# A change to a kernel

A Trainium2 kernel in raw Bass. Each change is traced through the code before it is run; then its result is given, and at the end why.

## The inputs

From the reference program:

~~~python
D_MODEL = 1024
BATCH = 1
SEQ = 128
DEPTH = 1
DEC_BATCH = 1
DEC_SEQ = 1024
PAST_LEN = 256
GRID_W = 64
MIX_WIDTH = D_MODEL
HG_WIDTH = MIX_WIDTH // 2
HG_HEAD_DIM = 128
HG_HEADS = HG_WIDTH // HG_HEAD_DIM
ATT_WIDTH = MIX_WIDTH - HG_WIDTH
HEAD_DIM = 64
N_HEADS = ATT_WIDTH // HEAD_DIM
N_KV_HEADS = 2
KV_WIDTH = N_KV_HEADS * HEAD_DIM
IN_WIDTH = 5 * HG_WIDTH + ATT_WIDTH + 2 * KV_WIDTH
D_FF = 128 * ((8 * D_MODEL // 3 + 127) // 128)
CHUNK = 16
Q_BLOCK = 128
ROPE_THETA = 10000.0
N_MOD = 9
ALPHA = (2.0 * DEPTH) ** 0.25
BETA = (8.0 * DEPTH) ** -0.25
LN_EPS = 1e-6
RMS_EPS = 1e-6
f32 = jnp.float32
kernel_name = "hymba_hgrn2_gqa_macaron_deepnorm_prefix_dit_step"
_drawn_inputs = setup_inputs
def setup_inputs(seed: int = 0) -> dict:
    key = jax.random.key(seed)
    ks = jax.random.split(key, 24)
    nrm = lambda k, shape, scale: scale * jax.random.normal(k, shape, f32)
    d = D_MODEL
    col_scale = jnp.ones((IN_WIDTH,), f32)
    col_scale = col_scale.at[HG_WIDTH:2 * HG_WIDTH].set(BETA).at[IN_WIDTH - KV_WIDTH:].set(BETA)
    return {
        "x_prompt": nrm(ks[0], (BATCH, SEQ, d), 1.0),
        "x_sample": nrm(ks[1], (DEC_BATCH, DEC_SEQ, d), 1.0),
        "cache_k": nrm(ks[2], (DEC_BATCH, DEPTH, PAST_LEN, N_KV_HEADS, HEAD_DIM), 1.0),
        "cache_v": nrm(ks[3], (DEC_BATCH, DEPTH, PAST_LEN, N_KV_HEADS, HEAD_DIM), 0.5),
        "state_hgrn_fwd": nrm(ks[4], (DEC_BATCH, DEPTH, HG_HEADS, HG_HEAD_DIM, HG_HEAD_DIM), 0.5),
        "state_hgrn_bwd": nrm(ks[5], (DEC_BATCH, DEPTH, HG_HEADS, HG_HEAD_DIM, HG_HEAD_DIM), 0.5),
        "c": nrm(ks[6], (DEC_BATCH, d), 1.0),
        "c_ctx": nrm(ks[7], (d,), 1.0),
        "w_mod": nrm(ks[8], (DEPTH, d, N_MOD * d), 0.5 * d ** -0.5),
        "b_mod": nrm(ks[9], (DEPTH, N_MOD * d), 0.02),
        "w_ffn1_in": nrm(ks[10], (DEPTH, d, 2 * D_FF), BETA * d ** -0.5),
        "w_ffn1_out": nrm(ks[11], (DEPTH, D_FF, d), BETA * D_FF ** -0.5),
        "w_ffn2_in": nrm(ks[12], (DEPTH, d, 2 * D_FF), BETA * d ** -0.5),
        "w_ffn2_out": nrm(ks[13], (DEPTH, D_FF, d), BETA * D_FF ** -0.5),
        "w_in": nrm(ks[14], (DEPTH, d, IN_WIDTH), d ** -0.5) * col_scale,
        "w_out": nrm(ks[15], (DEPTH, MIX_WIDTH, d), BETA * MIX_WIDTH ** -0.5),
        "q_norm_g": 1.0 + nrm(ks[16], (DEPTH, HEAD_DIM), 0.05),
        "k_norm_g": 1.0 + nrm(ks[17], (DEPTH, HEAD_DIM), 0.05),
        "hg_norm_g": 1.0 + nrm(ks[18], (DEPTH, HG_WIDTH), 0.05),
        "lb_logits_fwd": nrm(ks[19], (DEPTH + 1, HG_WIDTH), 0.5),
        "lb_logits_bwd": nrm(ks[20], (DEPTH + 1, HG_WIDTH), 0.5),
        "ln_g": 1.0 + nrm(ks[21], (DEPTH, 3, d), 0.05),
        "ln_b": nrm(ks[22], (DEPTH, 3, d), 0.02),
    }
def setup_inputs(seed=0):
    import zlib
    import numpy as np
    out = dict(_drawn_inputs(seed))
    spreads = {}
    factors = {'cache_k': 8.0,
     'cache_v': 8.0,
     'state_hgrn_fwd': 8.0,
     'state_hgrn_bwd': 8.0,
     'w_ffn1_in': 3.286,
     'w_ffn1_out': 3.288,
     'w_ffn2_in': 3.384,
     'w_ffn2_out': 3.376,
     'q_norm_g': 8.0,
     'hg_norm_g': 8.0}
    for name, (base, spread) in spreads.items():
        noise = np.random.default_rng([zlib.crc32(name.encode()), seed]).standard_normal(out[name].shape)
        drawn = base * np.exp(spread * noise) if base else spread * noise
        out[name] = __import__('jax').numpy.asarray(drawn.astype(out[name].dtype))
    for name, factor in factors.items():
        out[name] = (out[name] * factor).astype(out[name].dtype)
    return out
~~~

## The kernel

This version passes the check below. Parts that the changes do not touch are left out, as marked.

~~~python
from contextlib import ExitStack
import numpy as np
import concourse.bass as bass
from concourse import mybir
ALU = mybir.AluOpType
ACT = mybir.ActivationFunctionType
F32 = mybir.dt.float32
F16 = mybir.dt.float16
F32R = mybir.dt.float32r
I32 = mybir.dt.int32
AX_X = mybir.AxisListType.X
P = 128
D = 1024
KT = D // P
N_LAT, N_CTX = 1024, 128
TOK = N_LAT + N_CTX
NT = TOK // P
CTX_T = N_LAT // P
CH = 384
NCH = TOK // CH
TPC = CH // P
FF = 2816
NB = FF // P
GB = 2
NG = NB // GB
HGW = 512
HGH = 4
NH, NKV, DH = 8, 2, 64
# ... lines 29 to 31 left out
GRID_W = 64
N_MOD = 9
ALPHA = 2.0 ** 0.25
EPS = 1e-6
# ... lines 36 to 38 left out
SCAN = 32
# ... lines 40 to 47 left out
    def __init__(self, nc, base):
        self.nc, self.at = nc, base
# ... lines 50 to 55 left out
class Chain:
    def __init__(self, eng, sem):
        self.eng, self.sem, self.n = eng, sem, 0
    def __call__(self, ins):
        self.n += 1
        ins.then_inc(self.sem, 1)
        self.eng.wait_ge(self.sem, self.n)
class LoopChain(Chain):
    def begin(self, i, per, before=0):
# ... lines 65 to 71 left out
def power_of_two(nc, link, bound, q, s):
    link(nc.vector.tensor_scalar(q.bitcast(I32), bound.bitcast(I32), EXPONENT, None, ALU.bitwise_and))
    link(nc.vector.tensor_scalar(q, q, TINY, FULL, ALU.max, ALU.mult))
    link(nc.vector.reciprocal(s, q))
def spread_max(nc, K, out, column):
    return nc.tensor.matmul(out, column.broadcast_to([P, P]), K.ident[:], start=True, stop=True)
def largest(nc, out, x):
    return nc.vector.tensor_reduce(out, x, AX_X, ALU.max, apply_absolute_value=True)
class Feed:
    def __init__(self, K, ctx, nc, tag, src, tmp, banks, scale_i, shift_i, chunks=((0, 3), (3, 6), (6, 9))):
        self.K, self.nc, self.src, self.tmp, self.banks = K, nc, src, tmp, banks
        self.scale_i, self.shift_i, self.chunks = scale_i, shift_i, chunks
        sem = lambda n: K.semaphore(f"{tag}_{n}")
        self.turned, self.affine, self.hi, self.lo = sem("turned"), sem("affine"), sem("feed_hi"), sem("feed_lo")
# ... lines 86 to 99 left out
        K, nc, nb = self.K, self.nc, len(self.banks)
# ... lines 101 to 114 left out
    def scale(self, act, chunks=None):
# ... lines 116 to 118 left out
        K, nc = self.K, self.nc
# ... lines 120 to 127 left out
class Norm:
    def __init__(self, K, ctx, nc, tag, place, ln_i, gate_i, res_src, out_dst, gB, bB, xo, before=None):
        self.K, self.nc, self.ln_i, self.gate_i = K, nc, ln_i, gate_i
        self.res_src, self.out_dst, self.gB, self.bB, self.xo = res_src, out_dst, gB, bB, xo
        sem = lambda n: K.semaphore(f"{tag}_{n}")
        self.gate = place(f"{tag}_gate_rows", [P, 2, D])
        self.xs = place(f"{tag}_residual", [P, D])
        self.before = before
        if before is not None:
            self.gR, self.bR = place(f"{tag}_residual_ln_g", [P, D]), place(f"{tag}_residual_ln_b", [P, D])
        self.st = place(f"{tag}_stats", [P, 2, 6])
        self.mv = place(f"{tag}_meanvar", [P, NT, 2])
        self.rs = place(f"{tag}_rstd", [P, NT])
        self.half = place(f"{tag}_minus_half", [P, 1])
        self.gates, self.rows = sem("gate_rows_loaded"), sem("ln_rows_loaded")
        self.res, self.res_used = sem("residual_loaded"), sem("residual_used")
        self.chain, self.bn, self.rstd, self.z = sem("norm_chain"), sem("bn_done"), sem("rstd_done"), sem("z_done")
        self.pool_chain, self.xo_done, self.stored = sem("pool_chain"), sem("xo_done"), sem("x_stored")
    def load(self, sp, affine_free):
        K = self.K
# ... lines 148 to 165 left out
    def start(self, dve):
        self.link = Chain(dve, self.chain)
        if self.before is not None:
            dve.wait_ge(self.gates, 64)
            for rows in (self.gR, self.bR):
                self.link(self.nc.vector.tensor_scalar(rows[:], rows[:], ALPHA, None, ALU.mult))
    def sums(self, dve, t, Y, src=None, freed=None, inv=None):
# ... lines 173 to 198 left out
    def unit(self, dve, t, Y):
        dve.wait_ge(self.bn, t + 1)
        dve.wait_ge(self.rstd, t + 1)
        nc = self.nc
        nc.vector.tensor_scalar(Y[:, t, :], Y[:, t, :], self.mv[:, t, 0:1], self.rs[:, t:t + 1],
                                ALU.subtract, ALU.mult).then_inc(self.z, 1)
        if t == 0:
            dve.wait_ge(self.rows, 32)
        else:
            dve.wait_ge(self.stored, 16 * t)
        dve.wait_ge(self.z, t + 1)
        self.link(nc.vector.tensor_tensor(self.xo, Y[:, t, :], self.gB, ALU.mult))
        nc.vector.tensor_tensor(self.xo, self.xo, self.bB, ALU.add).then_inc(self.xo_done, 1)
    def pool(self, gp):
        nc = self.nc
        link = Chain(gp, self.pool_chain)
        link(nc.gpsimd.memset(self.half[:], -0.5))
        def rstd(t):
            gp.wait_ge(self.bn, t + 1)
            link(nc.gpsimd.tensor_scalar(self.rs[:, t:t + 1], self.mv[:, t, 1:2], EPS, None, ALU.add))
            nc.gpsimd.tensor_tensor(self.rs[:, t:t + 1], self.rs[:, t:t + 1], self.half[:], ALU.pow).then_inc(self.rstd, 1)
        for t in range(NT):
            rstd(t)
class Modulation:
    ROWS = (2, 5, 8)
    ORDER = (2, 3, 4, 6, 7, 5, 8)
    STEPS = 2 * KT
    picks = 10
    def __init__(self, K, nc, place, banks):
        self.K, self.nc = K, nc
        sem = lambda n: K.semaphore(f"mod_{n}")
# ... lines 230 to 232 left out
        self.row = place("gate_row", [4, 512])
# ... lines 234 to 246 left out
        self.w_used, self.chain, self.mod_ok, self.x_in = (sem(n) for n in ("w_used", "chain", "mod_ok", "x_in"))
# ... lines 248 to 250 left out
        self.summed, self.row_copied, self.row_out, self.late_read, self.late_ok = (
            sem(n) for n in ("summed", "row_copied", "rows_stored", "late_columns_read", "late_scaled"))
        self.w_mod = K.w_mod[0].rearrange("(k p) n -> p k n", p=P)
    def load_parameters(self, sp):
        K, rows1, rows2 = self.K, self.rows1, self.rows2
# ... lines 256 to 293 left out
        nc, K = self.nc, self.K
        link = Chain(gp, self.picked)
# ... lines 296 to 305 left out
        nc, K = self.nc, self.K
# ... lines 307 to 326 left out
    def sum_up(self, pe, n):
# ... lines 328 to 330 left out
        if m in self.ROWS:
            half = int(m == 5)
# ... lines 333 to 335 left out
        else:
            at = 16 * (3, 4, 6, 7).index(m)
# ... lines 338 to 347 left out
        K = self.K
# ... lines 349 to 356 left out
    def group(self, i):
        return self.K.mod[:, i * KT:(i + 1) * KT, :]
# ... lines 359 to 361 left out
        nc, K = self.nc, self.K
        self.link = link = Chain(dve, self.chain)
# ... lines 364 to 372 left out
        nc, K, link, bounds = self.nc, self.K, self.link, self.bounds
# ... lines 374 to 385 left out
    def step(self, dve, n):
# ... lines 387 to 389 left out
        load = 4 * g + k // 2
# ... lines 391 to 408 left out
        nc, K, M, link, bounds, ncol = self.nc, self.K, self.K.mod, self.link, self.bounds, self.ncol
# ... lines 410 to 435 left out
        nc, K, link, bounds = self.nc, self.K, self.link, self.bounds
# ... lines 437 to 443 left out
class Projections:
    CHUNKS = ((0, 1), (1, 3), (3, 6), (6, 9))
    W, NP, NH10 = 256, 3, NH + NKV
    def __init__(self, K, nc, place, banks, ring_at, odd_at, out_at):
        self.K, self.nc = K, nc
        W, NP, NH10 = self.W, self.NP, self.NH10
        sem = lambda n: K.semaphore(f"qkv_{n}")
# ... lines 451 to 455 left out
        self.part = [fixed(f"ffn1_gated_{i}", [P, D], out_at + 4096 * i) for i in range(2)]
# ... lines 457 to 460 left out
        self.gate = place("ffn1_gate_rows", [P, 2, D])
        self.rmax, self.wmax, self.wq, self.ws, self.winv = (
            place(f"qkv_w_{n}", [P, NP]) for n in ("row_max", "max", "unit", "scale", "inverse"))
        self.st, self.mv, self.rs = place("ffn1_stats", [P, 2, 6]), place("ffn1_meanvar", [P, NT, 2]), place("ffn1_rstd", [P, NT])
        self.ss, self.half = place("qkv_square_sums", [P, NT, NH10]), place("minus_half", [P, NH10])
# ... lines 466 to 468 left out
        self.raw_in, self.w_max, self.w_spread, self.w_scale, self.w_hi, self.w_lo = (
            sem(n) for n in ("w_loaded", "w_max", "w_max_spread", "w_scaled", "w_hi", "w_lo"))
        self.gates, self.res, self.res_used = sem("gates_loaded"), [sem("residual_even"), sem("residual_odd")], sem("residual_used")
        self.chain, self.bn, self.rstd, self.z, self.stored = (
            sem(n) for n in ("chain", "bn_done", "norm_rstd", "z_done", "z_stored"))
        self.acc, self.left, self.consts, self.squared, self.summed, self.qk_rstd, self.roped, self.pchain, self.cached = (
            sem(n) for n in ("accumulated", "left_psum", "consts", "squared", "summed", "rstd", "roped", "pool_chain", "cache_stored"))
# ... lines 476 to 493 left out
    def store(self, sp, old_h_read):
        K = self.K
# ... lines 496 to 513 left out
        nc, K, feed, W = self.nc, self.K, self.feed, self.W
# ... lines 515 to 572 left out
        nc, K, W, feed = self.nc, self.K, self.W, self.feed
# ... lines 574 to 616 left out
        nc, link = self.nc, self.link
# ... lines 618 to 626 left out
    def start(self, dve):
        self.link = Chain(dve, self.chain)
    def bracket(self, dve, t):
        nc, Y = self.nc, self.K.Y
        if t == 0:
            dve.wait_ge(self.gates, 32)
        dve.wait_ge(self.res[t % 2], 16 * (t // 2 + 1))
        self.link(nc.vector.tensor_tensor(Y[:, t, :], Y[:, t, :], self.gate[:, int(t == CTX_T), :], ALU.mult))
        nc.vector.scalar_tensor_tensor(Y[:, t, :], self.xs[t % 2][:], ALPHA, Y[:, t, :], ALU.mult, ALU.add).then_inc(self.res_used, 1)
    def vector(self, dve, py, hq, y_ready, y_added, done):
        nc, K, Y, feed, link, NH10 = self.nc, self.K, self.K.Y, self.feed, self.link, self.NH10
        def gated(t):
            part, v = self.part[t % 2], int(t == CTX_T)
            for half in range(2):
                m, cols = 2 * t + half, slice(half * 512, (half + 1) * 512)
# ... lines 642 to 652 left out
        def unit(t):
            dve.wait_ge(self.bn, t + 1)
            dve.wait_ge(self.rstd, t + 1)
            nc.vector.tensor_scalar(Y[:, t, :], Y[:, t, :], self.mv[:, t, 0:1], self.rs[:, t:t + 1],
                                    ALU.subtract, ALU.mult).then_inc(self.z, 1)
# ... lines 658 to 660 left out
        def turned(t):
# ... lines 662 to 669 left out
            A, B = self.ra[:].rearrange("p (h d) -> p h d", d=DH), self.rb[:].rearrange("p (h c s e) -> p h c s e", h=NH10, c=2, s=2)
# ... lines 671 to 731 left out
    def pool(self, gp):
        nc = self.nc
        link = Chain(gp, self.pchain)
        link(nc.gpsimd.memset(self.half[:], -0.5))
        def norm_root(t):
            gp.wait_ge(self.bn, t + 1)
            link(nc.gpsimd.tensor_scalar(self.rs[:, t:t + 1], self.mv[:, t, 1:2], EPS, None, ALU.add))
            nc.gpsimd.tensor_tensor(self.rs[:, t:t + 1], self.rs[:, t:t + 1], self.half[:, 0:1], ALU.pow).then_inc(self.rstd, 1)
        def qk_root(t):
            gp.wait_ge(self.summed, t + 1)
            link(nc.gpsimd.tensor_scalar(self.ss[:, t, :], self.ss[:, t, :], 1.0 / DH, EPS, ALU.mult, ALU.add))
            nc.gpsimd.tensor_tensor(self.ss[:, t, :], self.ss[:, t, :], self.half[:], ALU.pow).then_inc(self.qk_rstd, 1)
        for t in range(5):
            norm_root(t)
        qk_root(0)
        norm_root(5)
        qk_root(1)
        norm_root(6)
        norm_root(7)
# ... lines 751 to 769 stand in the diff
        sa = [place(f"{tag}_silu_{i}", [P, CH]) for i in range(2)]
        rmax, wmax, wq, ws, winv = (place(f"{tag}_win_{n}", [P, 2]) for n in ("row_max", "max", "unit", "scale", "inverse"))
        omax, oq, os_ = (place(f"{tag}_wout_{n}", [P, GB]) for n in ("max", "unit", "scale"))
        hmax = place(f"{tag}_h_max", [P, GB, NCH])
# ... lines 774 to 786 stand in the diff
        w_max, w_spread, w_scale, in_hi, in_lo = (sem(n) for n in ("win_max", "win_max_spread", "win_scaled", "win_hi", "win_lo"))
        out_in = [sem("wout_loaded_even"), sem("wout_loaded_odd")]
        o_scale, out_hi, out_lo = sem("wout_scaled"), sem("wout_hi"), sem("wout_lo")
        au, silu, hprod, h_hi, h_lo = sem("au_ready"), sem("silu_done"), sem("h_done"), sem("h_hi"), sem("h_lo")
        h_max, h_spread, h_scale = sem("h_max"), sem("h_max_spread"), sem("h_scaled")
        y_ready, y_added, chain = sem("y_ready"), sem("y_added"), sem("chain")
# ... lines 793 to 795 left out
        UPG = GB * NCH
        HPG = 2 * NT
        @block.sync
        def _(sp):
            def load_in(blk, par):
                for s in range(2):
                    sp.dma_start(wraw[par][:, s], wi_v[:, s, :, bass.ds(blk * P, P)]).then_inc(raw_in[par], 16)
            def load_out(blk, par):
                sp.dma_start(oraw[par][:], wo_v[:, bass.ds(blk, 1), :]).then_inc(out_in[par], 16)
            def group(i):
                sp.wait_ge(in_lo, i * GB + 2)
                load_in(i * GB + 3, 1)
                sp.wait_ge(in_lo, i * GB + 3)
                load_in(i * GB + 4, 0)
                sp.wait_ge(out_lo, i * GB + GB)
                for b in range(GB):
                    load_out(i * GB + (GB + b), b)
# ... lines 813 to 816 left out
            def first_group(i):
                done = Modulation.STEPS * (i - 1)
# ... lines 819 to 835 left out
                sp.wait_ge(out_lo, i * GB + GB)
# ... lines 837 to 850 left out
            sp.wait_ge(in_lo, 1)
            load_in(2, 0)
            if mod:
                mod.load_base(sp, 0)
                mod.loaded = 0
                late(0)
                for i in range(NG - 2):
# ... lines 858 to 863 stand in the diff
            load_in(NB - 1, 1)
            sp.wait_ge(out_lo, NB - GB)
            for b in range(GB):
                load_out(NB - GB + b, b)
            if mod:
                sp.wait_ge(mod.row_out, 96)
                qkv.load_gates(sp)
# ... lines 871 to 886 stand in the diff
                        if piece is not None and k % 2 == 0:
                            piece(half * KT // 2 + k // 2)
                        for w, a in PASSES:
                            last = nc.tensor.matmul(bank[:, 0:CH], win[b][w][:, half, k, :],
                                                    K.A[a][:, k, c * CH:(c + 1) * CH],
                                                    start=(n == 0), stop=(n == 3 * KT - 1))
                            n += 1
                last.then_inc(au, 1)
            def spread_win(blk, par):
# ... lines 896 to 904 stand in the diff
                for t in range(NT):
                    down_tile(i, t, bank_free)
            def down_tile(i, t, bank_free=None):
                pe.wait_ge(h_lo, i * UPG + GB * (t // TPC + 1))
                for half in range(2):
# ... lines 910 to 912 left out
                    pe.wait_ge(y_added, i * HPG + m + 1)
                    n = 0
                    for b in range(GB):
                        for a, w in PASSES:
                            last = nc.tensor.matmul(py[m % 3], h[a][:, b, t * P:(t + 1) * P],
                                                    wout[w][:, b, half * 512:(half + 1) * 512],
# ... lines 919 to 940 stand in the diff
            def opening_group():
                for k in range(KT):
                    mod.feed.turn_piece(pe, 0, k)
                for c in range(NCH):
                    pe.wait_ge(mod.feed.lo, KT * (c + 1))
# ... lines 946 to 948 left out
                pe.wait_ge(w_scale, 2)
# ... lines 950 to 952 left out
            def first_group(i):
# ... lines 954 to 965 left out
                if 2 <= i <= 8:
                    if mod.ORDER[i - 2] in mod.ROWS:
                        row = mod.ROWS.index(mod.ORDER[i - 2])
                        bank_free = lambda: pe.wait_ge(mod.row_copied, row + 1)
                        pe.wait_ge(y_added, (i - 1) * HPG + 3)
# ... lines 971 to 975 left out
                if i == 9:
                    pe.wait_ge(y_added, (i - 1) * HPG + 3)
                    qkv.spread(pe)
                    bank_free = lambda: pe.wait_ge(qkv.w_scale, 1)
# ... lines 980 to 982 left out
            if mod:
                mod.first_products(pe, spread_first)
                mod.first_spread(pe)
                opening_group()
                for i in range(1, NG):
                    first_group(i)
            else:
                spread_first()
# ... lines 991 to 1003 stand in the diff
                act.wait_ge(w_scale, blk + 1)
                nc.scalar.activation(win[par][0][:], wraw[par][:], ACT.Copy, scale=ws[:, par:par + 1]).then_inc(in_hi, 1)
            def wout_hi(i):
                act.wait_ge(o_scale, i + 1)
                for b in range(GB):
                    nc.scalar.activation(wout[0][:, b, :], oraw[b][:], ACT.Copy, scale=os_[:, b:b + 1]).then_inc(out_hi, 1)
            def hidden_hi(i, par):
                act.wait_ge(h_scale, i + 1)
                for c in range(NCH):
# ... lines 1013 to 1021 stand in the diff
            def group(i, par, first=False, last=False, row=None, weights=False):
                gate(i, 0, 0)
                if not first:
                    hidden_hi(i - 1, 1 - par)
                win_hi(i * GB + 1, 1)
# ... lines 1027 to 1029 left out
                    mod.copy_row(act, row)
                if weights:
                    qkv.weights_hi(act)
                if not last:
                    win_hi(i * GB + 2, 0)
                gate(i, 1, 0)
# ... lines 1036 to 1041 stand in the diff
                mod.feed.scale(act, (2,))
                win_hi(1, 1)
                gate(0, 0, 1)
                gate(0, 0, 2)
                win_hi(2, 0)
                gate(0, 1, 0)
# ... lines 1048 to 1050 left out
            if mod:
# ... lines 1052 to 1055 left out
                for i in range(1, NG):
                    m = mod.ORDER[i - 2] if 2 <= i <= 8 else None
                    group(i, i % 2, last=i == NG - 1, row=mod.ROWS.index(m) if m in mod.ROWS else None, weights=i == 9)
            else:
                win_hi(0, 0)
                group(0, 0, first=True)
                group(1, 1)
# ... lines 1063 to 1071 stand in the diff
            dve.sem_inc(hprod, 2)
            dve.sem_inc(y_added, 3)
            link = LoopChain(dve, chain)
            def win_max(blk, par, n):
                dve.wait_ge(raw_in[par], n * 32 + 32)
                largest(nc, rmax[:, par:par + 1], wraw[par][:].rearrange("p s k n -> p (s k n)")).then_inc(w_max, 1)
# ... lines 1078 to 1081 left out
            def win_scale(blk, par):
                win_power(blk, par)
                nc.vector.tensor_tensor(winv[:, par:par + 1], wq[:, par:par + 1], K.unit_a[:, unit_i:unit_i + 1],
                                        ALU.mult).then_inc(w_scale, 1)
                dve.wait_ge(w_scale, blk + 1)
            def win_lo(blk, par):
                dve.wait_ge(in_hi, blk + 1)
                nc.vector.scalar_tensor_tensor(win[par][1][:], wraw[par][:], ws[:, par:par + 1], win[par][0][:],
                                               ALU.mult, ALU.subtract).then_inc(in_lo, 1)
            def wout_scale(i):
                for b in range(GB):
                    dve.wait_ge(out_in[b], i * 16 + 16)
                    link(largest(nc, omax[:, b:b + 1], oraw[b][:]))
                link(nc.vector.tensor_scalar(oq[:].bitcast(I32), omax[:].bitcast(I32), EXPONENT, None, ALU.bitwise_and))
                link(nc.vector.tensor_scalar(oq[:], oq[:], TINY, FULL, ALU.max, ALU.mult))
                nc.vector.reciprocal(os_[:], oq[:]).then_inc(o_scale, 1)
            def wout_lo(i):
                dve.wait_ge(o_scale, i + 1)
                for b in range(GB):
# ... lines 1101 to 1109 stand in the diff
                                               ALU.mult, ALU.mult).then_inc(hprod, 1)
                dve.wait_ge(hprod, u + 3)
                link(largest(nc, hmax[:, b, c:c + 1], dst))
            def hidden_max(i):
                link(nc.vector.tensor_reduce(hrow[:], hmax[:], AX_X, ALU.max))
                link(nc.vector.tensor_tensor(hrow[:], hrow[:], oq[:], ALU.mult))
                nc.vector.tensor_reduce(htop[:], hrow[:], AX_X, ALU.max).then_inc(h_max, 1)
            def hidden_scale(i, last=False):
                dve.wait_ge(h_spread, i + 1)
                if not last:
                    dve.wait_ge(w_spread, i * GB + (GB + 2))
                link(nc.vector.tensor_reduce(hall[:], h_all, AX_X, ALU.max))
                power_of_two(nc, link, hall[:], hq[:], hs[:])
                nc.vector.tensor_scalar(hfac[:], oq[:], hs[:], None, ALU.mult).then_inc(h_scale, 1)
                dve.wait_ge(h_scale, i + 1)
            def hidden_lo(i, par):
                for c in range(NCH):
                    for b in range(GB):
                        at = slice(c * CH, (c + 1) * CH)
                        dve.wait_ge(h_hi, i * UPG + (c * GB + b + 1))
                        nc.vector.scalar_tensor_tensor(h[1][:, b, at], hf[par][:, b, at], hfac[:, b:b + 1], h[0][:, b, at],
                                                       ALU.mult, ALU.subtract).then_inc(h_lo, 1)
            def add(i, t, fresh=False):
                for half in range(2):
                    m = 2 * t + half
                    dst = Y[:, t, half * 512:(half + 1) * 512]
                    dve.wait_ge(y_ready, i * HPG + m + 1)
                    if fresh:
                        ins = nc.vector.tensor_scalar(dst, py[m % 3], hq[:], None, ALU.mult)
                    else:
                        ins = nc.vector.scalar_tensor_tensor(dst, py[m % 3], hq[:], dst, ALU.mult, ALU.add)
                    ins.then_inc(y_added, 1)
# ... lines 1142 to 1144 left out
            def group(i, par, n, first=False, fresh=False, last=False, at=None, late=None, brackets=False):
# ... lines 1146 to 1191 left out
                if brackets:
                    dve.wait_ge(y_added, i * HPG + 3)
# ... lines 1194 to 1197 left out
                    win_max(i * GB + 3, 1, n + 1)
                if more:
                    steps(at + 11, at + 13)
                if brackets:
                    qkv.bracket(dve, 6)
# ... lines 1203 to 1208 stand in the diff
                win_max(0, 0, 0)
                win_power(0, 0)
                dve.sem_inc(w_scale, 1)
                win_lo(0, 0)
                mod.first_columns(dve)
# ... lines 1214 to 1239 left out
            else:
# ... lines 1241 to 1250 left out
                with dve.Fori(2, NG - 1, 2) as i:
                    link.begin(i, per, link.at - per)
                    group(i, 0, i)
                    link.end()
                    link.begin(i + 1, per, link.at - per)
# ... lines 1256 to 1282 stand in the diff
        sem = lambda n: K.semaphore(f"att_{n}")
        NKT = 2 + NT
        LATK = 2 + CTX_T
        SC = DH ** -0.5
        NPT = 6
        NU = NT * NKV
# ... lines 1289 to 1304 left out
        cache_in, q_twice, v_hi, v_lo, turned, hi, lo, rows = (
# ... lines 1306 to 1317 left out
        first = [sum(tiles[:u]) for u in range(NU + 1)]
# ... lines 1319 to 1332 left out
        def _(sp):
# ... lines 1334 to 1339 left out
        def _(pe):
# ... lines 1341 to 1467 left out
        def _(act):
# ... lines 1469 to 1487 left out
            def exponents(u, s):
# ... lines 1489 to 1493 left out
                nc.scalar.activation(pr[u % 2][s][:, 0:tiles[u] * P], score_view(u, s), ACT.Exp, bias=low[:, u % 2, s:s + 1],
                                     scale=-1.0, accum_out=rsum[:, u % 2, s:s + 1]).then_inc(ex, 1)
# ... lines 1496 to 1543 left out
        def _(dve):
# ... lines 1545 to 1628 left out
        def _(gp):
# ... lines 1630 to 1652 left out
def hgrn_phase(nc, K, place, banks):
    with ExitStack() as ctx:
        sem = lambda n: K.semaphore(f"scan_{n}")
# ... lines 1656 to 1664 left out
        B = [[place(f"scan_buf_{d}_{i}", [P, TOK]) for i in range(4)] for d in range(2)]
# ... lines 1666 to 1681 left out
        (logf, sums, sums_e, dev, e_dev, factors) = (
            sem(n) for n in ("logf", "sums", "sums_exp", "deviation", "deviation_exp", "factors"))
# ... lines 1684 to 1686 left out
        stored, chain, pchain = sem("states_stored"), sem("chain"), sem("pool_chain")
        first_max, w_turned = K.wide[3][:, 0:5 * P], sem("first_w_max_spread")
        w_max, w_stored, w_spread, w_scale = sem("w_max"), sem("w_max_stored"), sem("w_max_loaded"), sem("w_scaled")
# ... lines 1690 to 1724 left out
        def _(sp):
# ... lines 1726 to 1732 left out
            def load(n, b):
                sp.wait_ge(w_lo, split_at[n - 1, b] + 1)
                sp.dma_start(raw[:, b], wv[:, :, COLS[b] + n * P:COLS[b] + (n + 1) * P]).then_inc(raw_in, 16)
            def spread_max(n, late):
                done = 2 * (n - 1) + late
                a, b = (4, 5) if late else (0, 4)
                sp.wait_ge(w_max, done + 1)
                if done:
                    sp.wait_ge(w_spread, 16 * done)
                flat = K.spread[a:b, :].rearrange("j p -> (j p)")
                sp.dma_start(flat.rearrange("(p j) -> p j", j=b - a), rmax[:, a:b]).then_inc(w_stored, 16)
                sp.wait_ge(w_stored, 16 * (done + 1))
                sp.dma_start(spread[:, a * P:b * P], flat.unsqueeze(0).broadcast_to([P, (b - a) * P])).then_inc(w_spread, 16)
# ... lines 1746 to 1769 left out
        def _(gp):
# ... lines 1771 to 1788 left out
            for h in range(HGH):
# ... lines 1790 to 1792 left out
                for t0, t1 in ((0, 4), (4, NT)):
                    for c in range(CPT):
                        rows = slice(c * SCAN, (c + 1) * SCAN)
# ... lines 1796 to 1798 left out
        def _(pe):
# ... lines 1800 to 1839 left out
            def weights(h, d, r):
                _, Bq, Bi, Bd = B[d]
# ... lines 1842 to 1856 left out
            def outputs(h, d, r):
                _, Bq, Bi, Bd = B[d]
# ... lines 1859 to 1991 left out
            def root(h):
                if h < 0:
                    return
                act.wait_ge(left, ring_at[h, "norm", NCH - 1] + 4)
                nc.scalar.activation(nb[:], nb[:], ACT.Exp, scale=-0.5).then_inc(rs_s, 1)
# ... lines 1997 to 2222 left out
def mix_out_phase(nc, K, place, banks):
    with ExitStack() as ctx:
        sem = lambda n: K.semaphore(f"mixout_{n}")
        Y = K.Y
# ... lines 2227 to 2229 left out
        otop, oall, oq, os_ = (place(f"mixout_o_{n}", [P, 1]) for n in ("top", "all_max", "unit", "scale"))
        tmp = [place(f"mixout_tmp_{i}", [P, CH]) for i in range(2)]
        gB, bB, xo = (place(f"mixout_{n}", [P, D]) for n in ("ln_g_rows", "ln_b_rows", "x_row"))
        norm = Norm(K, ctx, nc, "mixout", place, 1, 5, K.x1_rows, K.x2_rows, gB[:], bB[:], xo[:], before=0)
        feed = Feed(K, ctx, nc, "mixout", Y, tmp, banks[0:4], 7, 6)
        py = K.wide[2:4]
        raw_in = sem("w_loaded")
        o_max, o_spread, o_scale, w_scale, chain = (
            sem(n) for n in ("o_max", "o_max_spread", "o_scaled", "w_scaled", "chain"))
        w_hi, w_lo, o_hi, o_lo, y_ready, y_taken = (sem(n) for n in ("w_hi", "w_lo", "o_hi", "o_lo", "y_ready", "y_taken"))
# ... lines 2240 to 2316 left out
    half = DH // 2
    inv = 10000.0 ** (-np.arange(0, half, 2, dtype=np.float32) / half)
    n = np.arange(N_LAT)
    row = (n // GRID_W).astype(np.float32)[:, None] * inv
# ... lines 2321 to 2326 left out
    def semaphore(self, name):
        self.held.append(self.nc.alloc_semaphore(name))
        return self.held[-1]
# ... lines 2330 to 2334 left out
    K.nc, K.held = nc, []
    place = Plan(nc, (nc.sbuf_base + 63) // 64 * 64)
    K.ident = place("ident", [P, P])
    K.mod = place("mod_cols", [P, 72, 2])
    K.cols = place("param_cols", [P, C_END])
    K.lbd = place("lb_logit_difference", [P, 2, HGH])
    K.unit_a = place("act_units", [P, 8])
    K.A = [place("act_hi", [P, KT, TOK], F16), place("act_lo", [P, KT, TOK], F16)]
    K.o_at = place.at
    K.Y = place("Y", [P, NT, D])
# ... lines 2345 to 2403 left out
~~~

## The check

Each version is built for the chip and then run in the instruction-level simulator with its race detector on. The run must end, and the outputs must be finite and agree with the reference within bounds. A version can fail by a data race, a semaphore race, a deadlock, NaN or inf, wrong values, a read of memory that it has not written, or a refusal by the build. The simulator fills memory that was never written with NaN and refuses most reads of bytes that still belong to an earlier tile.

## Change 1, to the kernel above

~~~diff
--- before.py
+++ after.py
@@ -751,19 +751,97 @@
         norm_root(8)
         for t in range(2, NT):
             qk_root(t)
+class Ending:
+    def __init__(self, K, nc, tag, place, ln_i, gate_i, res_src, out_dst):
+        self.K, self.nc, self.ln_i, self.gate_i, self.res_src, self.out_dst = K, nc, ln_i, gate_i, res_src, out_dst
+        sem = lambda n: K.semaphore(f"{tag}_{n}")
+        self.gate, self.res = place(f"{tag}_gate_rows", [P, 2, D]), place(f"{tag}_residual", [P, NT, D])
+        self.gB, self.bB = place(f"{tag}_ln_g_rows", [P, D]), place(f"{tag}_ln_b_rows", [P, D])
+        self.part = [place(f"{tag}_gated_{i}", [P, D]) for i in range(2)]
+        self.st, self.mv, self.rs = place(f"{tag}_stats", [P, 2, 6]), place(f"{tag}_meanvar", [P, NT, 2]), place(f"{tag}_rstd", [P, NT])
+        self.half = place(f"{tag}_minus_half", [P, 1])
+        self.top, self.all, self.q, self.s = (place(f"{tag}_chunk_{n}", [P, NCH]) for n in ("top", "all_max", "unit", "scale"))
+        self.fac, self.row = place(f"{tag}_chunk_factor", [P, NCH, GB]), place(f"{tag}_chunk_row_max", [P, GB])
+        self.rows, self.chain, self.pchain, self.bracketed = sem("rows_loaded"), sem("end_chain"), sem("end_pool_chain"), sem("bracketed")
+        self.summed, self.bn, self.rstd, self.centred, self.unit, self.row_done, self.stored = (
+            sem(n) for n in ("summed", "bn_done", "rstd_done", "centred", "unit_rows", "rows_done", "rows_stored"))
+    def load(self, sp):
+        K = self.K
+        for v in range(2):
+            sp.dma_start(self.gate[:, v, :], K.mod_rows[v:v + 1, self.gate_i * D:(self.gate_i + 1) * D]
+                         .broadcast_to([P, D])).then_inc(self.rows, 16)
+        sp.dma_start(self.gB[:], K.ln_g[self.ln_i:self.ln_i + 1, :].broadcast_to([P, D])).then_inc(self.rows, 16)
+        sp.dma_start(self.bB[:], K.ln_b[self.ln_i:self.ln_i + 1, :].broadcast_to([P, D])).then_inc(self.rows, 16)
+        for t in range(NT):
+            sp.dma_start(self.res[:, t, :], self.res_src(t)).then_inc(self.rows, 16)
+    def store(self, sp):
+        for t in range(NT):
+            sp.wait_ge(self.row_done, t + 1)
+            sp.dma_start(self.out_dst(t), self.K.Y[:, t, :]).then_inc(self.stored, 16)
+        sp.wait_ge(self.stored, 16 * NT)
+    def pool(self, gp, y_added, summed_before):
+        nc, Y = self.nc, self.K.Y
+        link = Chain(gp, self.pchain)
+        link(nc.gpsimd.memset(self.half[:], -0.5))
+        gp.wait_ge(self.rows, 16 * (NT + 4))
+        for t in range(NT):
+            link(nc.gpsimd.tensor_scalar(self.res[:, t, :], self.res[:, t, :], ALPHA, None, ALU.mult))
+        def bracket(t):
+            gp.wait_ge(y_added, summed_before + 2 * t + 2)
+            link(nc.gpsimd.tensor_tensor(Y[:, t, :], Y[:, t, :], self.gate[:, int(t == CTX_T), :], ALU.mult))
+            nc.gpsimd.tensor_tensor(Y[:, t, :], Y[:, t, :], self.res[:, t, :], ALU.add).then_inc(self.bracketed, 1)
+        def root(t):
+            gp.wait_ge(self.bn, t + 1)
+            link(nc.gpsimd.tensor_scalar(self.rs[:, t:t + 1], self.mv[:, t, 1:2], EPS, None, ALU.add))
+            nc.gpsimd.tensor_tensor(self.rs[:, t:t + 1], self.rs[:, t:t + 1], self.half[:], ALU.pow).then_inc(self.rstd, 1)
+        def shift(t):
+            gp.wait_ge(self.unit, t + 1)
+            nc.gpsimd.tensor_tensor(Y[:, t, :], Y[:, t, :], self.bB[:], ALU.add).then_inc(self.row_done, 1)
+        for t in range(NT):
+            bracket(t)
+        for t in range(NT):
+            root(t)
+            if t:
+                shift(t - 1)
+    def start(self, dve):
+        self.link = Chain(dve, self.chain)
+        dve.wait_ge(self.rows, 16 * (NT + 4))
+    def tile(self, dve, t, py, y_ready, y_added, done):
+        nc, Y, link, part, c = self.nc, self.K.Y, self.link, self.part[t % 2], t // TPC
+        for half in range(2):
+            m, cols = 2 * t + half, slice(half * 512, (half + 1) * 512)
+            dve.wait_ge(y_ready, done + m + 1)
+            nc.vector.scalar_tensor_tensor(part[:, cols], py[m % 3], self.q[:, c:c + 1], self.gate[:, int(t == CTX_T), cols],
+                                           ALU.mult, ALU.mult).then_inc(y_added, 1)
+        dve.wait_ge(y_added, done + 2 * t + 5)
+        dve.wait_ge(self.bracketed, t + 1)
+        nc.vector.tensor_tensor(Y[:, t, :], Y[:, t, :], part[:], ALU.add).then_inc(self.summed, 1)
+        dve.wait_ge(self.summed, t + 1)
+        if t:
+            dve.wait_ge(self.bn, t)
+        for h in range(2):
+            link(nc.vector.bn_stats(self.st[:, h, :], Y[:, t, h * 512:(h + 1) * 512]))
+        nc.vector.bn_aggr(self.mv[:, t, :], self.st[:]).then_inc(self.bn, 1)
+        dve.wait_ge(self.bn, t + 1)
+        nc.vector.scalar_tensor_tensor(Y[:, t, :], Y[:, t, :], self.mv[:, t, 0:1], self.gB[:], ALU.subtract, ALU.mult).then_inc(self.centred, 1)
+    def unit_rows(self, act, t):
+        act.wait_ge(self.centred, t + 1)
+        act.wait_ge(self.rstd, t + 1)
+        self.nc.scalar.activation(self.K.Y[:, t, :], self.K.Y[:, t, :], ACT.Copy, scale=self.rs[:, t:t + 1]).then_inc(self.unit, 1)
+    def last_row(self, dve):
+        t, Y = NT - 1, self.K.Y
+        dve.wait_ge(self.centred, NT)
+        dve.wait_ge(self.rstd, NT)
+        self.nc.vector.scalar_tensor_tensor(Y[:, t, :], Y[:, t, :], self.rs[:, t:t + 1], self.bB[:], ALU.mult, ALU.add).then_inc(self.row_done, 1)
 def ffn_phase(nc, K, place, banks, tag, w_in, w_out, res_src, out_dst, gate_i, ln_i, unit_i, first=False):
     with ExitStack() as ctx:
         sem = lambda n: K.semaphore(f"{tag}_{n}")
         Y = K.Y
         win = [[place(f"{tag}_win_{s}_{x}", [P, 2, KT, P], F16) for x in ("hi", "lo")] for s in range(2)]
-        raw_at = place.at
         wraw = [place(f"{tag}_win_raw_{s}", [P, 2, KT, P]) for s in range(2)]
-        gB = nc.alloc_sbuf_tensor_at(f"{tag}_ln_g_rows", [P, D], F32, offset=raw_at)
-        bB = nc.alloc_sbuf_tensor_at(f"{tag}_ln_b_rows", [P, D], F32, offset=raw_at + 4 * D)
         wout = [place(f"{tag}_wout_{x}", [P, GB, D], F16) for x in ("hi", "lo")]
         out_at = place.at
         oraw = [place(f"{tag}_wout_raw_{s}", [P, D]) for s in range(GB)]
-        xo = nc.alloc_sbuf_tensor_at(f"{tag}_x_row", [P, D], F32, offset=out_at)
         hf = [place(f"{tag}_h_{x}", [P, GB, TOK]) for x in ("even", "odd")]
         odd_at = place.at - 4 * GB * TOK
         h = [place(f"{tag}_h_{x}", [P, GB, TOK], F16) for x in ("hi", "lo")]
@@ -774,13 +852,13 @@
         hrow = place(f"{tag}_h_row_max", [P, GB])
         htop, hall, hq, hs = (place(f"{tag}_h_{n}", [P, 1]) for n in ("top", "all_max", "unit", "scale"))
         hfac = place(f"{tag}_h_factor", [P, GB])
-        mod = qkv = norm = None
+        mod = qkv = end = None
         if first:
             mod = Modulation(K, nc, place, banks)
             place.at = max(place.at, mod.ring_at + 49152)
             qkv = Projections(K, nc, place, banks, mod.ring_at, odd_at, out_at)
         else:
-            norm = Norm(K, ctx, nc, tag, place, ln_i, gate_i, res_src, out_dst, gB[:], bB[:], xo[:])
+            end = Ending(K, nc, tag, place, ln_i, gate_i, res_src, out_dst)
         pa, pu, py = banks[0:2], banks[2:4], banks[4:7]
         h_all, w_all = banks[7][:, 0:P], [banks[7][:, P:2 * P], banks[7][:, 2 * P:3 * P]]
         raw_in = [sem("win_loaded_even"), sem("win_loaded_odd")]
@@ -858,6 +936,7 @@
                     first_group(i)
             else:
                 group(0)
+                end.load(sp)
                 with sp.Fori(1, NG - 2, 1) as i:
                     group(i)
             sp.wait_ge(in_lo, NB - 2)
@@ -871,16 +950,16 @@
                 qkv.load_residuals(sp)
                 qkv.store(sp, lambda: sp.wait_ge(h_lo, (NG - 1) * UPG))
             else:
-                norm.load(sp, lambda: sp.wait_ge(in_lo, NB))
+                end.store(sp)
         @block.tensor
         def _(pe):
-            def up(i, b, c, piece=None):
+            def up(i, b, c, piece=None, n=None):
                 blk = i * GB + b
-                u = i * UPG + (b * NCH + c)
+                s = (b * NCH + c if n is None else n) % 2
+                u = i * UPG + (b * NCH + c if n is None else n)
                 if c == 0:
                     pe.wait_ge(in_lo, blk + 1)
                 pe.wait_ge(hprod, u + 1)
-                s = (b * NCH + c) % 2
                 for half, bank in ((0, pa[s]), (1, pu[s])):
                     n = 0
                     for k in range(KT):
@@ -896,9 +975,9 @@
                 pe.wait_ge(w_max, blk + 1)
                 pe.wait_ge(w_scale, blk)
                 spread_max(nc, K, w_all[par], rmax[:, par:par + 1]).then_inc(w_spread, 1)
-            def spread_h(i, last=False):
+            def spread_h(i):
                 pe.wait_ge(h_max, i + 1)
-                pe.wait_ge(w_scale, i * GB + (GB if last else GB + 1))
+                pe.wait_ge(w_scale, min(i * GB + GB + 1, NB) if mod else i * GB + (GB + 1))
                 spread_max(nc, K, h_all, htop[:]).then_inc(h_spread, 1)
             def down(i, bank_free=None):
                 pe.wait_ge(out_lo, i * GB + GB)
@@ -919,22 +998,46 @@
                                                     start=(n == 0), stop=(n == 3 * GB - 1))
                             n += 1
                     last.then_inc(y_ready, 1)
-            def group(i, first=False, last=False):
+            def group(i, first=False):
                 up(i, 0, 0)
                 if not first:
                     spread_h(i - 1)
                 spread_win(i * GB + 1, 1)
                 up(i, 0, 1)
                 up(i, 0, 2)
-                if not last:
-                    if not first:
-                        pe.wait_ge(h_scale, i)
-                    pe.wait_ge(w_scale, i * GB + 2)
-                    spread_win(i * GB + 2, 0)
+                if not first:
+                    pe.wait_ge(h_scale, i)
+                pe.wait_ge(w_scale, i * GB + 2)
+                spread_win(i * GB + 2, 0)
                 if not first:
                     down(i - 1)
                 for c in range(NCH):
                     up(i, 1, c)
+            def spread_chunk(c):
+                pe.wait_ge(h_max, NG + c)
+                pe.wait_ge(h_scale, NG - 1 + c)
+                pe.wait_ge(w_scale, NB)
+                spread_max(nc, K, h_all, end.top[:, c:c + 1]).then_inc(h_spread, 1)
+            def last_group(i):
+                up(i, 0, 0, n=0)
+                spread_h(i - 1)
+                spread_win(i * GB + 1, 1)
+                up(i, 0, 1, n=1)
+                down(i - 1)
+                up(i, 1, 0, n=2)
+                up(i, 1, 1, lambda k: spread_chunk(0) if k == 4 else None, n=3)
+                pe.wait_ge(out_lo, NB)
+                for t in (0, 1):
+                    down_tile(i, t)
+                spread_chunk(1)
+                down_tile(i, 2)
+                up(i, 0, 2, n=4)
+                down_tile(i, 3)
+                up(i, 1, 2, n=5)
+                down_tile(i, 4)
+                spread_chunk(2)
+                for t in (5, 6, 7, 8):
+                    down_tile(i, t)
             def spread_first():
                 pe.wait_ge(w_max, 1)
                 spread_max(nc, K, w_all[0], rmax[:, 0:1]).then_inc(w_spread, 1)
@@ -991,13 +1094,11 @@
                 group(0, first=True)
                 with pe.Fori(1, NG - 1, 1) as i:
                     group(i)
-                group(NG - 1, last=True)
-            spread_h(NG - 1, last=True)
+                last_group(NG - 1)
             if mod:
+                spread_h(NG - 1)
                 pe.wait_ge(out_lo, NB)
                 qkv.tensor(pe, lambda t: down_tile(NG - 1, t))
-            else:
-                down(NG - 1)
         @block.scalar
         def _(act):
             def win_hi(blk, par):
@@ -1013,9 +1114,9 @@
                     for b in range(GB):
                         nc.scalar.activation(h[0][:, b, c * CH:(c + 1) * CH], hf[par][:, b, c * CH:(c + 1) * CH], ACT.Copy,
                                              scale=hfac[:, b:b + 1]).then_inc(h_hi, 1)
-            def gate(i, b, c):
-                u = i * UPG + (b * NCH + c)
-                s = (b * NCH + c) % 2
+            def gate(i, b, c, n=None):
+                s = (b * NCH + c if n is None else n) % 2
+                u = i * UPG + (b * NCH + c if n is None else n)
                 act.wait_ge(au, u + 1)
                 act.wait_ge(hprod, u + 1)
                 nc.scalar.activation(sa[s][:], pa[s][:, 0:CH], ACT.Silu, scale=winv[:, b:b + 1]).then_inc(silu, 1)
@@ -1036,6 +1137,29 @@
                 wout_hi(i)
                 gate(i, 1, 1)
                 gate(i, 1, 2)
+            def chunk_hi(c):
+                act.wait_ge(h_scale, NG + c)
+                for b in range(GB):
+                    nc.scalar.activation(h[0][:, b, c * CH:(c + 1) * CH], hf[0][:, b, c * CH:(c + 1) * CH], ACT.Copy,
+                                         scale=end.fac[:, c, b:b + 1]).then_inc(h_hi, 1)
+            def last_group(i):
+                gate(i, 0, 0, n=0)
+                hidden_hi(i - 1, 1)
+                win_hi(i * GB + 1, 1)
+                gate(i, 0, 1, n=1)
+                wout_hi(i)
+                gate(i, 1, 0, n=2)
+                chunk_hi(0)
+                gate(i, 1, 1, n=3)
+                chunk_hi(1)
+                end.unit_rows(act, 0)
+                gate(i, 0, 2, n=4)
+                end.unit_rows(act, 1)
+                end.unit_rows(act, 2)
+                gate(i, 1, 2, n=5)
+                chunk_hi(2)
+                for t in range(3, NT - 1):
+                    end.unit_rows(act, t)
             def opening_group():
                 mod.feed.scale(act, (0, 1))
                 gate(0, 0, 0)
@@ -1063,9 +1187,9 @@
                 with act.Fori(2, NG - 1, 2) as i:
                     group(i, 0)
                     group(i + 1, 1)
-                group(NG - 1, 0, last=True)
-            hidden_hi(NG - 1, 0)
+                last_group(NG - 1)
             if mod:
+                hidden_hi(NG - 1, 0)
                 qkv.scalar(act)
         @block.vector
         def _(dve):
@@ -1101,9 +1225,9 @@
                     dve.wait_ge(out_hi, i * GB + (b + 1))
                     nc.vector.scalar_tensor_tensor(wout[1][:, b, :], oraw[b][:], os_[:, b:b + 1], wout[0][:, b, :],
                                                    ALU.mult, ALU.subtract).then_inc(out_lo, 1)
-            def product(i, par, b, c):
-                u = i * UPG + (b * NCH + c)
-                s = (b * NCH + c) % 2
+            def product(i, par, b, c, n=None):
+                s = (b * NCH + c if n is None else n) % 2
+                u = i * UPG + (b * NCH + c if n is None else n)
                 dst = hf[par][:, b, c * CH:(c + 1) * CH]
                 dve.wait_ge(silu, u + 1)
                 nc.vector.scalar_tensor_tensor(dst, pu[s][:, 0:CH], winv[:, b:b + 1], sa[s][:],
@@ -1203,6 +1327,56 @@
                     qkv.bracket(dve, 7)
                 product(i, par, 1, 2)
                 hidden_max(i)
+            def chunk_max(c):
+                link(nc.vector.tensor_tensor(end.row[:], hmax[:, :, c], oq[:], ALU.mult))
+                nc.vector.tensor_reduce(end.top[:, c:c + 1], end.row[:], AX_X, ALU.max).then_inc(h_max, 1)
+                dve.wait_ge(h_max, NG + c)
+            def chunk_scale(c):
+                dve.wait_ge(h_spread, NG + c)
+                link(nc.vector.tensor_reduce(end.all[:, c:c + 1], h_all, AX_X, ALU.max))
+                power_of_two(nc, link, end.all[:, c:c + 1], end.q[:, c:c + 1], end.s[:, c:c + 1])
+                nc.vector.tensor_scalar(end.fac[:, c, :], oq[:], end.s[:, c:c + 1], None, ALU.mult).then_inc(h_scale, 1)
+                dve.wait_ge(h_scale, NG + c)
+            def chunk_lo(i, c):
+                for b in range(GB):
+                    at = slice(c * CH, (c + 1) * CH)
+                    dve.wait_ge(h_hi, i * UPG + (c * GB + b + 1))
+                    nc.vector.scalar_tensor_tensor(h[1][:, b, at], hf[0][:, b, at], end.fac[:, c, b:b + 1], h[0][:, b, at],
+                                                   ALU.mult, ALU.subtract).then_inc(h_lo, 1)
+            def last_group(i):
+                tile = lambda t: end.tile(dve, t, py, y_ready, y_added, i * HPG)
+                dve.wait_ge(h_lo, i * UPG - UPG)
+                product(i, 0, 0, 0, n=0)
+                hidden_scale(i - 1)
+                win_scale(i * GB + 1, 1)
+                hidden_lo(i - 1, 1)
+                win_lo(i * GB + 1, 1)
+                product(i, 0, 0, 1, n=1)
+                for t in range(NT):
+                    add(i - 1, t)
+                wout_scale(i)
+                product(i, 0, 1, 0, n=2)
+                chunk_max(0)
+                wout_lo(i)
+                chunk_scale(0)
+                chunk_lo(i, 0)
+                product(i, 0, 1, 1, n=3)
+                chunk_max(1)
+                end.start(dve)
+                tile(0)
+                chunk_scale(1)
+                chunk_lo(i, 1)
+                tile(1)
+                tile(2)
+                product(i, 0, 0, 2, n=4)
+                tile(3)
+                product(i, 0, 1, 2, n=5)
+                chunk_max(2)
+                chunk_scale(2)
+                chunk_lo(i, 2)
+                for t in range(4, NT):
+                    tile(t)
+                end.last_row(dve)
             def opening_group():
                 mod.columns(dve)
                 mod.x_max(dve)
@@ -1256,27 +1430,18 @@
                     group(i + 1, 1, i + 1)
                     link.end()
                 link.begin(NG - 1, per, link.at - per)
-                group(NG - 1, 0, NG - 1, last=True)
-            hidden_scale(NG - 1, last=True)
-            hidden_lo(NG - 1, 0)
+                last_group(NG - 1)
             if mod:
+                hidden_scale(NG - 1, last=True)
+                hidden_lo(NG - 1, 0)
                 qkv.vector(dve, py, hq[:], y_ready, y_added, (NG - 1) * HPG)
-            else:
-                norm.start(dve)
-                for t in range(NT + 1):
-                    if t < NT:
-                        add(NG - 1, t)
-                        dve.wait_ge(y_added, (NG - 1) * HPG + 2 * t + 5)
-                        norm.sums(dve, t, Y)
-                    if t >= 1:
-                        norm.unit(dve, t - 1, Y)
         @block.gpsimd
         def _(gp):
             if mod:
                 mod.constants(gp)
                 qkv.pool(gp)
             else:
-                norm.pool(gp)
+                end.pool(gp, y_added, 3 + (NG - 2) * HPG)
 def attention_phase(nc, K, place, banks):
     HPK = NH // NKV
     with ExitStack() as ctx:
~~~

### Trace

1. The hunks in diff order.
 - `Ending` replaces `Norm` in the second FFN. It adds gate, residual, gB, bB, part and statistics buffers, per-chunk scales, and semaphores rows, bracketed, summed, bn, rstd, centred, unit, row_done and stored.
 - `ffn_phase` drops the aliased gB, bB and xo, and builds `end`.
 - SP: `end.load(sp)` follows `group(0)`, and `end.store(sp)` closes.
 - PE: `up` takes `n`, `spread_h` changes its wait, and `spread_chunk` and `last_group` are new.
 - ACT: `gate` takes `n`; `chunk_hi` and `last_group` are new.
 - DVE: `product` takes `n`; `chunk_max`, `chunk_scale`, `chunk_lo` and `last_group` are new.
 - Pool: `end.pool(gp, y_added, 3 + (NG - 2) * HPG)`.
 Constants: NG=11, NB=22, GB=2, NCH=3, UPG=6, HPG=18, NT=9, TPC=3.

2. Space, in bytes per partition.
 - K: A 36864, Y 36864, ident 512, mod 576, lbd 32, unit_a 32, making 74880 plus cols.
 - FFN: win 16384, wraw 16384, wout 8192, oraw 8192, hf 18432, h 9216, sa 3072, making 79872.
 - Ending: gate 8192, residual 36864, gB and bB 8192, part 8192, making 61440 plus about 300.
 The sum is near 216500. The Trainium skill's SBUF page gives 224 KiB active (229376) and about 208 KiB (212992) after descriptor scratch. Is it over? The passing first FFN has 154752 + `mod.ring_at + 49152` + gate rows 8192 = 212096 if the ring lies after the FFN buffers. The gate row (2048), cols and statistics would come on top, above 212992 too. That suggests the scratch is not fully reserved here, but ring_at and the limit stand in left-out lines. This stays a risk, not a finding.

3. `up` with `n`: `s` and `u` are computed before the inner `n = 0`, so the shadowing does no harm. The last group issues (0,0),(0,1),(1,0),(1,1),(0,2),(1,2) as n=0..5 on PE, ACT and DVE alike. hprod starts at 2 and reaches 62 after ten groups. `up` n=3 waits for 64, which product n=1 gives, the same s. Bank parity holds. `if c == 0` covers in_lo for b=1 at n=2, and b=0 at n=0.

4. The piece lambda fires at `half * KT // 2 + k // 2 == 4`, which is half 1, k 0, between the pa and pu accumulations. It writes bank 7 only, so neither sum is cut.

5. Bank 7 counts. h_max is 10 after ten groups; `chunk_max(0)` makes 11 = NG. h_spread goes 10 to 11, and h_scale is 10 after `hidden_scale(9)`. `spread_chunk(0)` waits for h_max 11, h_scale 10, w_scale 22. `win_scale(21)` gives 22. `spread_chunk(1)` waits for h_scale 11, which follows DVE's read of h_all. `hidden_scale(9)` waits for w_spread 22, so `spread_win(21)` has finished before DVE reads the bank. PE writes and DVE reads of bank 7 are ordered.

6. Does chunk 0 overwrite h or wout under `down(9)`? `chunk_hi(0)` waits for h_scale 11, after `spread_chunk(0)`, which PE issues after `down(9)`. The tensor page says matmuls complete in program order. wout_hi waits for o_scale, which DVE raises after all `add(9, t)`. hf[0] is protected by `dve.wait_ge(h_lo, i * UPG - UPG)` = 54. All ordered.

7. PSUM py. y_added is 183 after add(9). down_tile m waits for 180+m+1, so m=3 needs 184, the read of m=0. `tile(0)` waits for 185, both its reads. h_lo is 60, then 62, 64, 66 by chunk; tile 0 needs 62, tile 3 needs 64, tile 6 needs 66. part[t % 2] is rewritten only after `summed`. Consistent.

8. Pool bracket: 165+2t+2 is exactly `add(9, t)` finished. It computes Y*gate + ALPHA*res; `tile` adds py*q*gate. The algebra agrees with chunk c = t // 3. Rows: 2+1+1+9 = 13 DMAs, 208 = `16 * (NT + 4)`, a full total. Pool touches SBUF only.

9. Deadlock? DVE at `chunk_scale(1)` needs PE tiles 0 and 1. m=3 needs 184, and `tile(0)` gave 185. Product n=4 needs ACT gate n=4, which is behind `unit_rows(0)`, which needs rstd 1. Pool reaches root(0) after nine brackets, all fed by add(9). `unit_rows(2)` needs centred 3, done before product n=4. Product n=5 follows tile 3; PE issues `down_tile(3)` before up n=5. `spread_chunk(2)` needs h_max 13 after product n=5, and PE's tile 4 (m=8: 189, m=9: 190) is met by tile 3 (191). No cycle appears.

10. Output rows. SP does `sp.wait_ge(self.row_done, t + 1)` and then stores `Y[:, t, :]`. Who raises row_done? Pool's `shift(t)` for t=0..7, and DVE's `last_row` for row 8. Two engines share it, so is row 8's increment ordered after all eight shifts?
 - `last_row` waits for centred 9 and rstd 9.
 - Pool's loop is `root(t)` and then `shift(t - 1)`. Its last trip issues `root(8)`, raising rstd to 9, and only then `shift(7)`.
 - `shift(7)` waits for unit 8, from ACT `unit_rows(7)`.
 So rstd 9 orders `last_row` after root(8), with shift(6) ahead of it on Pool, but says nothing of shift(7).

11. The values: row_done is 7 after shift(6). If `last_row` finishes first it becomes 8. SP's wait for t=7 is `wait_ge(row_done, 8)`, and the DMA reads `Y[:, 7, :]` while `shift(7)` may still be adding bB. Does any other wait cover it? `last_row` has no wait on unit or row_done, and SP has none but row_done. Nothing closes it. The timing also points that way: after rstd 9, DVE runs one 1024-element pass while Pool runs a two-input add of 1024, which the GPSIMD page puts at about twice the Vector time. The wait for 8 can be met by either engine's increment.

12. Remaining: the final stored wait is a total (144). `bn`, `mv` and `rs` reads wait on bn and rstd. DVE's centring and ACT's scaling are ordered by centred, shift by unit.

13. Ranking: the space sum could stop the build, but the passing sizes speak against it. On the printed lines the fault is row_done: Pool's eighth increment and DVE's increment are unordered and both can satisfy SP's wait for 8, with an unordered read of Y row 7 behind it. The forecast is that a semaphore race is reported, the data race on row 7 being its consequence.

Verdict before the run: it fails with a semaphore race (chance of passing: 7 in 100).

### Result

The version failed with a semaphore race.

~~~text
SemaphoreRace: SP (I-19826) waits for semaphore $171 ffn2_rows_done >= 8, which can be met by Pool (I-22733) (incremented it to 8) and also by DVE (I-22622) (incremented it to 9): on hardware the wait may pass after either.
~~~

## Trying a fix

Steps 10 and 11 found it: SP waits for `ffn2_rows_done` >= 8, the t=7 store, and Pool's `shift(7)` (to 8) and DVE's `last_row` (to 9) both raise it unordered. `last_row` must wait until all `NT - 1` Pool increments have landed, which keeps both row paths.

~~~diff
--- before.py
+++ after.py
@@ -833,4 +833,5 @@
         dve.wait_ge(self.centred, NT)
         dve.wait_ge(self.rstd, NT)
+        dve.wait_ge(self.row_done, NT - 1)
         self.nc.vector.scalar_tensor_tensor(Y[:, t, :], Y[:, t, :], self.rs[:, t:t + 1], self.bB[:], ALU.mult, ALU.add).then_inc(self.row_done, 1)
 def ffn_phase(nc, K, place, banks, tag, w_in, w_out, res_src, out_dst, gate_i, ln_i, unit_i, first=False):
~~~

With the wait, DVE's increment follows Pool's eight, so 8 always means rows 0 to 7 are finished and 9 adds row 8. No deadlock is added: `shift(7)` needs `unit` 8 from ACT's `unit_rows(7)`, whose centred and rstd counts come before `last_row`. No buffer or count changes. The other new counters appear to have one raising engine each. What remains is a fault hidden behind this one, in a left-out line or in the values. Chance of passing: 88 in 100.

The patched version passed the check.

The passing run confirms that, with Pool's eight increments ordered before DVE's ninth, the reported race is gone; the patched version was not run on a chip. The patch cures the fault but orders more than needed: `last_row` touches only row 8, yet now waits for `shift(7)` on row 7, so the possible overlap of those two is given up. By the code, a separate semaphore for row 8, waited for in `store`, would keep it.

## Why change 1 failed

The deciding rule is that a wait for at least a count must not be met while an increment that it counts is still to come. An increment that the wait does not count is safe when it is ordered after the wait, or after all the increments that the wait counted; it races when it is ordered after neither and the wait can also be met by it in place of one that it counted, as by DVE's increment here. Before the change, `Norm.unit` on DVE was the only printed place that raised `xo_done`, for every row, so one engine's order kept that count; the store's own wait stands in a left-out line.

On a chip, by the code, DVE finishing first would let SP store row 7 before or during Pool's addition of `bB`, so the output row could be wrong (not run). The Trainium skill (Trainium Architecture — The Big Picture) describes engines as parallel and synchronised only through semaphores.

The trace in hindsight. The forecast was right, and steps 10 and 11 decided it. The recounted numbers hold: 183 and 185 for `y_added`, 208 for the rows, 165 for the Pool base and 54 for `h_lo`.

One remark is not borne out. Step 11 says "The timing also points that way", but in the simulated run Pool made its increment before DVE; the fault needed no timing.

Step 2's space doubt is settled: the kernel built. Its hint that the scratch is "not fully reserved" rested on left-out lines. The freedom from deadlock in step 9 and the ordering in steps 5 to 8 are supported by the run of the patched version, which keeps those lines.

To carry over. When a change moves an item of a per-row series to another engine, list every engine that increments the series' semaphore. For each wait below the total, check that every increment it does not count is ordered after the wait or after the increments it counts.
